# A change to a kernel

A Trainium2 kernel in raw Bass. Each change is traced through the code before it is run; then its result is given, and at the end why.

## The inputs

From the reference program:

~~~python
D_MODEL = 1024
BATCH = 1
SEQ = 256
DEPTH = 2
HEAD_DIM = 64
N_FOX = 6
N_DSA = 5
N_SB = 5
N_IDX_HEADS = 8
IDX_DIM = 64
TOPK_MAX = 256
N_MEM = 256
N_CA_HEADS = 4
CA_HEAD_DIM = 128
D_FF = 2816
ROPE_THETA = 10000.0
Q_BLOCK = 128
NORM_EPS = 1e-6
N_BRANCH = 3
HALF_STEP = 0.5
FGATE_BIAS_OFFSET = 3.0
FOX_W = N_FOX * HEAD_DIM
DSA_W = N_DSA * HEAD_DIM
SB_W = N_SB * HEAD_DIM
CA_W = N_CA_HEADS * CA_HEAD_DIM
IN_SPLITS = (3 * FOX_W, N_FOX, 3 * DSA_W, N_IDX_HEADS * IDX_DIM, IDX_DIM, N_IDX_HEADS, 3 * SB_W, N_BRANCH * D_MODEL)
D_IN = 3 * FOX_W + N_FOX + 3 * DSA_W + N_IDX_HEADS * IDX_DIM + IDX_DIM + N_IDX_HEADS + 3 * SB_W + N_BRANCH * D_MODEL
MIX_WIDTH = D_MODEL
SSD_HEADS = 8
SSD_HEAD_DIM = 64
SSD_INNER = SSD_HEADS * SSD_HEAD_DIM
SSD_GROUPS = 2
SSD_STATE = 128
SSD_CONV = 4
SSD_CHUNK = 256
SSD_XBC = SSD_INNER + 2 * SSD_GROUPS * SSD_STATE
SC_HEADS = 4
SC_HEAD_DIM = 64
SC_WIDTH = SC_HEADS * SC_HEAD_DIM
SC_CONV = 3
NSA_HEADS = 4
NSA_HEAD_DIM = 64
def setup_inputs(seed=0):
    out = dict(first_inputs(seed))
    for name, value in second_inputs(seed + 1).items():
        if name != "x":
            out[name + "_2"] = value
    return out
def setup_inputs(seed=0):
    import zlib
    import numpy as np
    out = dict(_drawn_inputs(seed))
    spreads = {}
    factors = {'ca_norm': 6.855,
     'mem_norm': 6.093,
     'ssd_d_2': 5.052,
     'ssd_norm_w_2': 3.205,
     'cmp_k_pos_2': 64.0,
     'cmp_v_pos_2': 28.475,
     'ffn_norm_w_2': 3.147,
     'ffn_conv_b_2': 3.199,
     'final_norm_w_2': 8.691,
     'ffn2_norm': 3.374}
    for name, (base, spread) in spreads.items():
        noise = np.random.default_rng([zlib.crc32(name.encode()), seed]).standard_normal(out[name].shape)
        drawn = base * np.exp(spread * noise) if base else spread * noise
        out[name] = jnp.asarray(drawn.astype(out[name].dtype))
    for name, factor in factors.items():
        out[name] = (out[name] * factor).astype(out[name].dtype)
    return out
~~~

## The kernel

This version passes the check below. Parts that the changes do not touch are left out, as marked.

~~~python
import numpy as np
import concourse.bass as bass
from concourse import mybir
import itertools
from contextlib import ExitStack
F32 = mybir.dt.float32
I32 = mybir.dt.int32
ALU = mybir.AluOpType
ACT = mybir.ActivationFunctionType
AX = mybir.AxisListType
P = 128
D = 1024
S = 256
T = S // P
C = D // P
# ... lines 16 to 26 left out
N_J = 11
# ... lines 28 to 59 left out
    half = HD // 2
# ... lines 61 to 97 left out
class Banks:
    def __init__(self, n, where):
        self.n, self.where, self.queue = n, where, [(b, None) for b in range(4)]
    def count(self, entries):
        for i in range(entries):
            b, last = self.queue[i]
            if isinstance(last, str):
                self.queue[i] = (b, (last, self.n(last)))
    def oldest(self):
        self.count(1)
        return self.queue[0][1]
    def take(self, kind, releaser="dve_released"):
        b, _ = self.queue.pop(0)
        self.queue.append((b, releaser))
# ... lines 112 to 121 left out
        self.queue = [(b, r) for b, r in self.queue if b < 4]
# ... lines 123 to 125 left out
        self.queue = [(b, None) for b, _ in self.queue]
    def released(self, name="dve_released"):
        return self.n.value(name) + sum(r == name for _, r in self.queue)
def build(nc, io, out, plan, found):
    const_at, _ = constants()
    n_const = sum(w for _, w in const_at.values())
    ctx = ExitStack()
    with ctx:
        ctx.enter_context(nc.allow_non_contiguous_dma(reason="a few broadcast vectors"))
        def sb(name, shape, dt=F32):
            return ctx.enter_context(nc.sbuf_tensor(name, shape, dt))
        ring = [sb(f"ring{r}", [P, SLOT]) for r in range(RING)]
        xT = sb("xT", [P, C, S])
        xg = sb("xg", [P, C, S])
        hT = sb("hT", [P, C, S])
        memN = sb("memN", [P, C, S])
        rbc = sb("rbc", [P, S])
# ... lines 143 to 151 left out
        rows1 = sb("rows1", [P, P])
# ... lines 153 to 156 left out
        b4 = sb("b4", [P, 4, S])
# ... lines 158 to 160 left out
        bank = [ctx.enter_context(nc.psum_tensor(f"bank{i}", [P, 512], F32)) for i in range(8)]
# ... lines 162 to 164 left out
        ident = K("ident")
# ... lines 166 to 223 left out
        final_gain, out_rows = ca(D), ca(T, D)
# ... lines 225 to 246 left out
        sem = {name: ctx.enter_context(nc.semaphore(name)) for name in (
            [f"weights_in{r}" for r in range(RING)]
            + ["ident_in", "x_in0", "x_in1", "consts_in",
               "gains_in", "rows1_in", "rows2_in", "bcast_in",
               "positions_in", "mem_in",
               "down_used",
# ... lines 253 to 287 left out
        def seen(engine, kind):
            i = seen_at.get((engine, kind), 0)
            seen_at[engine, kind] = i + 1
            return bank[where[kind][i]]
# ... lines 292 to 309 left out
        SLOTS2C = [X2[2:4], X2[4:6], X2[6:8]]
        SLOTS2Z = [Z2[0:2], Z2[2:4]]
# ... lines 312 to 325 stand in the diff
            return gains[:, 16 * i + 8 * l + c:16 * i + 8 * l + c + 1]
        def gain2(l, at, c=0):
# ... lines 328 to 356 left out
        class Loader:
            def __init__(self, sp, n):
                self.sp, self.n, self.g, self.used = sp, n, 0, [None] * RING
            def slot(self, used_by):
                last = self.used.pop(0)
                self.used.append(used_by)
                if last:
                    self.sp.wait_ge(sem[last[0]], self.n(*last))
# ... lines 365 to 372 left out
            def down(self, w, l, rows, order=None):
                slots = -(-rows // (2 * P))
                tail = slots - tail_of(slots)
                for k in range(slots):
                    r = self.slot(("down_used", 1) if k < tail else ("acc_done", 4 if k == tail else 0))
                    v = ring[r][:, :].rearrange("p (c n) -> p c n", n=D)
                    first = P * order[2 * k] if order else 2 * P * k
# ... lines 380 to 416 left out
        def _(sp):
# ... lines 418 to 457 left out
            for l in range(DEPTH):
# ... lines 459 to 463 left out
                for half in range(2):
                    r = ld.slot(("cmp_done", 1))
                    v = ring[r][:, :].rearrange("p (j n) -> p j n", n=P)
                    for p0, w in ((0, "cmp_k_w1_2"), (HD, "cmp_v_w1_2")):
                        sp.dma_start(v[p0:p0 + HD, :, :],
# ... lines 469 to 472 left out
                for tiles in SLOTS2Z:
# ... lines 474 to 483 stand in the diff
        def of(g):
# ... lines 485 to 499 left out
        def _(pe):
            n = Counts()
            banks = Banks(n, where)
            slots = Slots(n)
            def free(kind, releaser="dve_released"):
                last = banks.oldest()
                if last:
                    pe.wait_ge(sem[last[0]], last[1])
                return bank[banks.take(kind, releaser)]
            def acc(m):
                return bank[4 + m // 2][:, (m % 2) * S:(m % 2 + 1) * S]
            def up(b, view, a, width, src, first=False, tile=None):
                for k in range(C):
                    if tile is not None and k == C // 2:
                        norm_step(tile - 0.5)
                    if first and k % 2 == 0:
                        pe.wait_ge(sem["xg_ready"], n("xg_ready"))
# ... lines 517 to 526 left out
            def norm_step(tile):
# ... lines 528 to 536 left out
                elif tile == factors_at:
# ... lines 538 to 542 left out
                    for src, a in ((rstd, 0), (rstd2, S)) if two else ((rstd, 0),):
                        for t in range(T):
                            mm = pe.matmul(bank[5][:, a + t * P:a + (t + 1) * P], src[:, t:t + 1].to_broadcast([P, P]),
                                           ident, start=True, stop=True)
# ... lines 547 to 549 left out
            late = [False]
# ... lines 551 to 587 left out
            def down(src, chunks, ready, last_rows=P):
                d = Down(src, range(chunks), last_rows)
                n_slots = -(-chunks // 2)
                first = 2 * (n_slots - tail_of(n_slots))
# ... lines 592 to 616 left out
            def gate_tiles(count):
                for _ in range(count // 2):
# ... lines 619 to 621 left out
                    for j in range(2):
                        b = free("gate_done", "act_released")
                        up(b, view, j * P, P, hT).then_inc(sem["gate_done"], 1)
# ... lines 625 to 651 left out
            def vec_turn(f):
                if f in (16, 18):
# ... lines 654 to 656 left out
                    for g in range(4):
                        mm = pe.transpose(b[:, g * P:(g + 1) * P], rows2[:, l, g, :], ident)
                    mm.then_inc(sem["turn_done"], 1)
            def ffn_s(between=None):
                gu0 = n.value("gu_ready")
                for f in range(EARLY_S):
                    view, loaded = slots.next(2)
                    view = view.rearrange("p (c n) -> p c n", n=S)
                    pe.wait_ge(*loaded)
                    for half in range(2):
                        b = free("up_done", "gu_ready" if half else "dve_released")
                        up(b, view, half * P, P, xg, first=(f == 0 and half == 0), tile=2 * f + half)\
                            .then_inc(sem["up_done"], 1)
                        norm_step(2 * f + half)
                pe.wait_ge(sem["t_ready"], n("t_ready"))
                for f in range(EARLY_S, N_F):
                    slots.next(2)
# ... lines 674 to 684 stand in the diff
                              (a22, t4, ra, 4, False)), snap0)
                    n("snapped", 4)
                    sum_slots.append((slots.loaded, ("product_done", n("product_done", 7)), (slots.r, None)))
                    if between:
                        between(f)
                down_s(PASS, lambda: pe.wait_ge(sem["gu_ready"], gu0 + N_F - 1))
# ... lines 691 to 694 left out
            def products(seven, snap0):
                for a, b_, out_, snap, start in seven:
                    if snap:
                        pe.wait_ge(sem["snapped"], snap0 + snap)
# ... lines 699 to 701 left out
                    mm.then_inc(sem["product_done"], 1)
            def ffn2_s():
                gu0, gate0, snap0 = n.value("gu_ready"), n.value("gate_ready"), n.value("snapped")
                for p, f in enumerate(ORDER2[:EARLY2]):
# ... lines 706 to 708 left out
                    for half in range(2 if f < 21 else 1):
                        b = free("up_done")
                        up(b, view, half * P, P, xg, first=(p == 0 and half == 0)).then_inc(sem["up_done"], 1)
                        norm_step(2 * p + half)
                pe.wait_ge(sem["t_ready"], n("t_ready"))
                for q in range(len(ORDER2) - EARLY2):
# ... lines 715 to 718 left out
                    ra, rb, rc = (bank[k][:, 0:P] for k in SETS[1 - q % 2])
# ... lines 720 to 722 left out
                    if q == 1:
                        pe.wait_ge(sem["dve_released"], banks.released())
                    if q >= 2:
                        pe.wait_ge(sem["gate_ready"], gate0 + EARLY2 + q - 1)
                        pe.wait_ge(sem["snapped"], snap0 + 5 * (q - 1))
# ... lines 728 to 733 left out
                    pe.wait_ge(sem["gate_ready"], gate0 + len(ORDER2) - tiles)
                    pe.wait_ge(sem["snapped"], snap0 + 5 * (last_ - tiles))
                down_s(PASS2, lambda: read(1), lambda: read(0), lambda: pe.wait_ge(sem["gu_ready"], gu0 + len(ORDER2)),
                       ALONE)
# ... lines 738 to 742 left out
            def down_s(passes, first_banks, second_banks=None, all_gu=None, alone=()):
                tg0, pairs_ = n.value("tg_ready"), passes[-1][-1] + 1
                for half in range(2):
# ... lines 746 to 749 left out
                    for js in passes:
                        view, _ = slots.next(2 + 2 * len(alone) if js == passes[-1] else 2)
# ... lines 752 to 758 left out
                        def product(name, where_, part, k):
                            j = js[k]
                            moving = dict(P1=guT[:, 2 * j, 0:P], P2=guT[:, 2 * j + 1, 0:P], P3=guT[:, 2 * j + 1, P:S],
                                          P4=Tg[:, j, 3, :], P5=Tg[:, j, 0, :], P6=Tg[:, j, 1, :], P7=Tg[:, j, 2, :])[name]
                            for m in range(2):
                                mm = pe.matmul(bank[4 * half + where_][:, S * part + P * m:S * part + P * (m + 1)],
                                               stat[name][:, k, P * m:P * (m + 1)], moving,
                                               start=(j == 0 and part == 0 and m == 0), stop=(j == pairs_ - 1),
                                               skip_group_check=True)
                            return mm
# ... lines 769 to 809 left out
                            last[i].then_inc(sem["attn_done"], 1)
# ... lines 811 to 828 left out
                pe.matmul(b[:, S + 8:S + 16], incl, lf[:, 1, :], start=False, stop=True).then_inc(sem["attn_done"], 1)
# ... lines 830 to 833 left out
                pe.wait_ge(sem["dve_released"], banks.released() - T)
# ... lines 835 to 847 left out
                      .then_inc(sem["attn_done"], 1)
# ... lines 849 to 856 left out
                        .then_inc(sem["attn_done"], 1)
# ... lines 858 to 882 left out
                        .then_inc(sem["attn_done"], 1)
# ... lines 884 to 899 left out
                        .then_inc(sem["attn_done"], 1)
# ... lines 901 to 913 left out
                        pe.wait_ge(sem["dve_released"], outputs_kept)
# ... lines 915 to 947 left out
                    pe.wait_ge(sem["dve_released"], queries - 2 + 2 * i)
# ... lines 949 to 954 left out
                        mm.then_inc(sem["attn_done"], 1)
# ... lines 956 to 972 left out
                    mm.then_inc(sem["attn_done"], 1)
                weighed = banks.released() - CA_H
                down(coT, CA_H, lambda k: (sem["dve_released"], weighed + k + 1))
            def mixer2():
                def tiles_of(slots_, kind="proj_done", releaser="dve_released"):
                    for tiles in slots_:
# ... lines 979 to 981 left out
                        for j, (name, i, _) in enumerate(tiles):
                            early = name == "sc" and i < 4
# ... lines 984 to 998 left out
                                mm.then_inc(sem["attn_done"], 1)
# ... lines 1000 to 1011 left out
                pe.wait_ge(sem["dve_released"], banks.released() - 2)
# ... lines 1013 to 1045 left out
                          start=True, stop=True).then_inc(sem["attn_done"], 1)
                for h in range(SSD_H):
                    b = free("attn_done")
                    spread_row(b[:, 0:S], h, 32 * (h % 4), 32, S, True, True).then_inc(sem["attn_done"], 1)
                tiles_of(SLOTS2C[2:3])
                pe.wait_ge(sem["dve_released"], banks.released() - 2)
# ... lines 1052 to 1058 left out
                            mm.then_inc(sem["attn_done"], 1)
# ... lines 1060 to 1065 left out
                    mm.then_inc(sem["attn_done"], 1)
# ... lines 1067 to 1071 left out
                      .then_inc(sem["attn_done"], 1)
# ... lines 1073 to 1078 left out
                                   for h in (2 * i, 2 * i + 1)]).then_inc(sem["attn_done"], 1)
# ... lines 1080 to 1092 left out
                pe.wait_ge(sem["act_released"], banks.released("act_released"))
# ... lines 1094 to 1099 left out
                        .then_inc(sem["attn_done"], 1)
# ... lines 1101 to 1106 left out
                mm.then_inc(sem["attn_done"], 1)
# ... lines 1108 to 1111 left out
                for t in range(T):
                    mm = pe.matmul(b[:, t * P:(t + 1) * P], rstd[:, t:t + 1].to_broadcast([P, P]), ident,
                                   start=True, stop=True)
                mm.then_inc(sem["attn_done"], 1)
                out_.chunk(3)
                scaled = n.value("operand_ready")
                out_.tail(4, lambda k: (sem["operand_ready"], scaled + k - 3))
# ... lines 1119 to 1129 stand in the diff
                    for t in range(T):
                        mm = pe.transpose(acc(m)[:, t * P:(t + 1) * P], x_in[:, t, m * P:(m + 1) * P], ident)
                mm.then_inc(sem["acc_done"], 1)
                n("acc_done")
            pe.wait_ge(sem["rows1_in"], 16 * 5)
# ... lines 1135 to 1141 stand in the diff
                late[0] = True
                proj(UP1)
                for cols in TOK1:
                    tokens(len(cols), sum(w for _, w, _ in cols), hT)
# ... lines 1146 to 1154 left out
            for half in range(2):
                for k in range(2):
                    pe.wait_ge(sem["xg_ready"], n("xg_ready"))
# ... lines 1158 to 1162 left out
                    mm.then_inc(sem["attn_done"], 1)
            norm_step(0)
        @block.scalar
        def _(act):
# ... lines 1167 to 1169 left out
            def norm(order=range(4), two=False):
                for k in order:
                    act.wait_ge(sem["x_ready"], n("x_ready"))
                    ins = act.activation(hT[:, 2 * k:2 * k + 2, :], xT[:, 2 * k:2 * k + 2, :], ACT.Square)
                    for j in range(2 if two else 0):
                        ins = act.activation((a4, b4)[k // 2][:, 2 * (k % 2) + j, :], xT[:, 2 * k + j, :], ACT.Square,
                                             scale=gains[:, 80 + 2 * k + j:81 + 2 * k + j])
                    ins.then_inc(sem["sq_done"], 1)
# ... lines 1178 to 1235 left out
            def ffn_s(between=None):
                def sigmoid(f):
                    act.wait_ge(sem["gate_ready"], n("gate_ready"))
                    act.activation(e4[:, f % 4, :], a4[:, f % 4, :], ACT.Sigmoid).then_inc(sem["gate_sigmoid"], 1)
                for f in range(EARLY_S):
                    if f < EARLY_S - 1:
                        sigmoid(f)
                    n("up_done", 2)
# ... lines 1244 to 1250 stand in the diff
                        if k == 3:
                            sigmoid(f - 1)
                        act.wait_ge(sem["product_done"], p0 + product)
                        act.activation(keep[:, k, :], src, ACT.Copy).then_inc(sem["snapped"], 1)
# ... lines 1255 to 1258 left out
            def ffn2_s(l):
# ... lines 1260 to 1263 left out
                def gate_tap(p):
                    act.wait_ge(sem["gate_ready"], n("gate_ready"))
                    first_tap(e4[:, p % 4, :], a4[:, p % 4, :], p, 0).then_inc(sem["gate_tapped"], 1)
                def up_part(p, tap):
                    if tap == 2:
                        first_tap(ups[:, p % 4, :], b4[:, p % 4, :], p, 1)
                        return
                    c = 66 + 44 * tap + 22 + ORDER2[p]
                    if tap == 1:
                        act.wait_ge(sem["up_convolved"], n.value("up_convolved"))
                        n("up_convolved")
                    act.activation(up_parts[:, tap, :], b4[:, p % 4, :], ACT.Copy, scale=vecs2[:, l, c:c + 1])                       .then_inc(sem["up_tapped"], 1)
                def silu(p):
                    w = min(P, D_FF2 - ORDER2[p] * P)
                    act.wait_ge(sem["conv_done"], n("conv_done"))
# ... lines 1279 to 1298 stand in the diff
                    keep = snaps[p % 2]
                    p0 = n.value("product_done")
                    def snap(k, product, src):
                        if p < len(ORDER2):
# ... lines 1303 to 1312 stand in the diff
                    if q:
                        up_part(p - 1, 1)
                        up_part(p - 1, 0)
                    snap(3, 5, ra)
                    silu(p - 1)
                    if p < len(ORDER2):
                        act.wait_ge(sem["product_done"], p0 + 7)
                        act.activation(b4[:, p % 4, 0:P], ra, ACT.Copy).then_inc(sem["snapped"], 1)
# ... lines 1321 to 1335 left out
            def loads2(l, part):
# ... lines 1337 to 1344 left out
                elif part < 5:
                    tap = part - 1
# ... lines 1347 to 1360 left out
                else:
                    b0 = 16 + 24 * l
                    load(bcast[:, b0:b0 + 8], io["ssd_dt_bias_2"][l].partition_broadcast(P), "bcast_in")
                    load(bcast[:, b0 + 8:b0 + 16], io["ssd_a_log_2"][l].partition_broadcast(P), "bcast_in")
# ... lines 1365 to 1371 stand in the diff
                    act.wait_ge(sem["sin_in"], n("sin_in"))
# ... lines 1373 to 1391 left out
                    act.wait_ge(sem["attn_done"], n("attn_done"))
# ... lines 1393 to 1408 left out
                for j in range(2):
                    for t in range(T):
                        act.wait_ge(sem["gate_done"], n("gate_done"))
                        act.activation(cv[:, t, 2 * P * j:2 * P * (j + 1)], seen("act", "gate_done")[:, 0:2 * P],
                                       ACT.Copy).then_inc(sem["act_released"], 1)
# ... lines 1414 to 1455 left out
        def _(pool):
# ... lines 1457 to 1479 left out
            def turned_sums(js):
# ... lines 1481 to 1487 stand in the diff
                if l == 0:
                    power(mem_rstd[:, :], mem_ms[:, :], 2, "mem_rstd_done")
                turned_sums(range(4, N_J))
                for _ in range(3):
# ... lines 1492 to 1495 left out
            def ffn2_s(l):
                gu0, snap0 = n.value("gu_ready"), n.value("snapped")
                def taps(p):
# ... lines 1499 to 1502 left out
                    pool.wait_ge(sem["up_tapped"], n("up_tapped"))
# ... lines 1504 to 1510 stand in the diff
                    keep = snaps[p % 2]
                    pool.tensor_tensor(b4[:, p % 4, P:S], keep[:, 3, :], keep[:, 1, :], ALU.add)\
                        .then_inc(sem["up_summed"], 1)
                    if due[0][0] <= p - 3:
                        at, j = due.pop(0)
                        pool.wait_ge(sem["gu_ready"], gu0 + at + 1)
# ... lines 1517 to 1519 left out
                for at, j in due:
                    pool.wait_ge(sem["gu_ready"], gu0 + at + 1)
# ... lines 1522 to 1532 left out
        def _(v):
            n = Counts()
            def ts(out_, in_, s1, s2, op0, op1=None):
                if op1 is None:
                    return v.tensor_scalar(out_, in_, s1, None, op0=op0)
                return v.tensor_scalar(out_, in_, s1, s2, op0=op0, op1=op1)
            def tt(out_, a, b, op):
                return v.tensor_tensor(out_, a, b, op)
            def stt(out_, in0, s, in1, op0, op1):
                return v.scalar_tensor_tensor(out_, in0, s, in1, op0=op0, op1=op1)
# ... lines 1543 to 1546 left out
            def boundary(kind, gained, scale=1.0):
                def add_squares(k):
                    v.wait_ge(sem["sq_done"], n("sq_done"))
                    if k:
                        tt(hT[:, 0:2, :], hT[:, 0:2, :], hT[:, 2 * k:2 * k + 2, :], ALU.add)
                        v.drain()
                for k in range(4):
                    xs = xT[:, 2 * k:2 * k + 2, :]
# ... lines 1555 to 1564 stand in the diff
                        .then_inc(sem["xg_ready"], 1)
                    if k:
                        add_squares(k - 1)
                add_squares(3)
                tt(hT[:, 0, :], hT[:, 0, :], hT[:, 1, :], ALU.add).then_inc(sem["sums_ready"], 1)
            def two_factors():
# ... lines 1571 to 1576 left out
                ts(ms[:, :], rstd2[:, :], 1.0 / D, EPS, ALU.mult, ALU.add).then_inc(sem["ms_done"], 1)
# ... lines 1578 to 1580 left out
                v.tensor_copy(topw[:, 0, :], bank[5][:, 0:S])
                v.tensor_copy(rbc[:, :], bank[5][:, S:2 * S])
                v.drain()
# ... lines 1584 to 1591 stand in the diff
            def normed(factors=row_factors):
                factors()
                for k in range(2):
                    tt(hT[:, 4 * k:4 * k + 4, :], xg[:, 4 * k:4 * k + 4, :], spread(4), ALU.mult)\
# ... lines 1596 to 1601 left out
            def rope_angles(part):
# ... lines 1603 to 1620 left out
                else:
                    ts(ang, ang, 3.1415925, -3.1415925, ALU.min, ALU.max).then_inc(sem["sin_in"], 1)
                v.drain()
            ROPE_AT = {8: 0, 9: 1, 12: 2, 13: 3, 18: 4, 19: 5, 20: 6}
            def mem_work(f):
                if f == 8:
                    v.wait_ge(sem["mem_squared"], n("mem_squared", T))
                    ts(mem_ms[:, :], mem_ss[:, :], 1.0 / D, EPS, ALU.mult, ALU.add).then_inc(sem["ms_done"], 1)
# ... lines 1629 to 1654 left out
            def make_sums():
                i = made[0]
                made[0] += 1
                loaded, _, (r, js) = sum_slots[i]
                if i >= 3:
                    v.wait_ge(sem[sum_slots[i - 3][1][0]], sum_slots[i - 3][1][1])
                v.wait_ge(sem[loaded[0]], loaded[1])
                a11, a12, a21, a22 = blocks_up(r) if js is None else blocks_down(r, js)
                s1, s2, s3, s4 = sums_of(i, P, 4) if js is None else sums_of(i, S, js)
                tt(s1, a21, a22, ALU.add)
                tt(s3, a11, a21, ALU.subtract)
                v.drain()
                tt(s2, s1, a11, ALU.subtract)
                v.drain()
                tt(s4, a12, s2, ALU.subtract).then_inc(sem["sums_made"], 1)
            def turn_h():
                for k in range(2):
                    tt(hT[:, 4 * k:4 * k + 4, :], xg[:, 4 * k:4 * k + 4, :], spread(4), ALU.mult)
                v.drain()
                b11, b12, b21, b22 = hT[:, 0:4, 0:P], hT[:, 0:4, P:S], hT[:, 4:8, 0:P], hT[:, 4:8, P:S]
                t1, t2, t3, t4 = (Th[:, k, :, :] for k in range(4))
                tt(t1, b12, b11, ALU.subtract)
                tt(t3, b22, b12, ALU.subtract)
                v.drain()
                tt(t2, b22, t1, ALU.subtract)
                v.drain()
                tt(t4, b21, t2, ALU.subtract).then_inc(sem["t_ready"], 1)
            def ffn_s(between=None):
                def early(f):
                    j = f % 4
                    v.wait_ge(sem["up_done"], n("up_done"))
                    tt(a4[:, j, :], seen("dve", "up_done")[:, 0:S], rbc[:, :], ALU.mult)\
                        .then_inc(sem["dve_released"], 1)
                    v.drain().then_inc(sem["gate_ready"], 1)
                    v.wait_ge(sem["up_done"], n("up_done"))
                    tt(b4[:, j, :], seen("dve", "up_done")[:, 0:S], rbc[:, :], ALU.mult)
                    v.wait_ge(sem["gate_sigmoid"], n("gate_sigmoid"))
# ... lines 1692 to 1707 stand in the diff
                    v.wait_ge(sem["product_done"], p0 + 4)
                    tt(a4[:, j, P:S], keep[:, 2, :], rc, ALU.add)
                    v.wait_ge(sem["product_done"], p0 + 6)
                    tt(a4[:, j, 0:P], keep[:, 0, :], rb, ALU.add).then_inc(sem["gate_ready"], 1)
                    make_sums()
                    v.wait_ge(sem["snapped"], k0 + 4)
# ... lines 1714 to 1718 left out
                    v.wait_ge(sem["product_done"], p0 + 7)
                    tt(guT[:, f, 0:P], a4[:, j, 0:P], ra, ALU.mult).then_inc(sem["gu_ready"], 1)
# ... lines 1721 to 1724 left out
            def boundary_s(kind, gained, scale, rope=False, alone=False, last_products=None):
                squares_at = {0: (), 2: (2,), 1: (1,), 3: (3,)} if alone else {0: (2,), 2: (), 3: (3,), 1: (1,)}
                def add_squares(k):
                    v.wait_ge(sem["sq_done"], n("sq_done"))
                    for first in squares_at[k]:
                        if first:
                            tt(hT[:, 0:2, :], hT[:, 0:2, :], hT[:, 2 * first:2 * first + 2, :], ALU.add)
                            if kind == "two":
                                q = (a4, b4)[first // 2][:, 2 * (first % 2):2 * (first % 2) + 2, :]
                                tt(a4[:, 0:2, :], a4[:, 0:2, :], q, ALU.add)
                            v.drain()
                def half(p):
                    def product(where_, part):
                        return bank[4 * p + where_][:, S * part:S * (part + 1)].rearrange("p (m s) -> p m s", s=P)
# ... lines 1739 to 1759 left out
                        ins.then_inc(sem["x_ready"], 1)
# ... lines 1761 to 1764 left out
                    stt(x11, p2, scale, x11, ALU.mult, ALU.add).then_inc(sem["x_ready"], 1)
                    if alone:
                        stt(x22, product(3, 1), scale, x22, ALU.mult, ALU.add).then_inc(sem["x_ready"], 1)
# ... lines 1768 to 1770 left out
                        v.drain().then_inc(sem["xg_ready"], 2)
# ... lines 1772 to 1775 left out
                            .then_inc(sem["xg_ready"], 1)
# ... lines 1777 to 1795 left out
                tt(hT[:, 0, :], hT[:, 0, :], hT[:, 1, :], ALU.add).then_inc(sem["sums_ready"], 1)
            def col(l, c):
                return vecs2[:, l, c:c + 1]
            def ffn2_s(l):
                def raw(p):
                    v.wait_ge(sem["up_done"], n("up_done"))
                    tt(a4[:, p % 4, :], seen("dve", "up_done")[:, 0:S], rbc[:, :], ALU.mult)\
                        .then_inc(sem["dve_released"], 1)
                    v.drain().then_inc(sem["gate_ready"], 1)
                    if ORDER2[p] < 21:
                        v.wait_ge(sem["up_done"], n("up_done"))
                        tt(b4[:, p % 4, :], seen("dve", "up_done")[:, 0:S], rbc[:, :], ALU.mult)\
                            .then_inc(sem["dve_released"], 1)
                        v.drain().then_inc(sem["up_raw"], 1)
                def conv(p):
                    d, src, c = e4[:, p % 4, :], a4[:, p % 4, :], 66 + ORDER2[p]
                    v.wait_ge(sem["gate_tapped"], n("gate_tapped"))
                    stt(d[:, 1:S], src[:, 0:S - 1], col(l, c + 44), d[:, 1:S], ALU.mult, ALU.add)
                    v.drain()
                    stt(d[:, 2:S], src[:, 0:S - 2], col(l, c), d[:, 2:S], ALU.mult, ALU.add).then_inc(sem["conv_done"], 1)
                def product(p):
                    f = ORDER2[p]
                    w = min(P, D_FF2 - f * P)
                    v.wait_ge(sem["silu_done"], n("silu_done"))
                    if w == P:
                        v.wait_ge(sem["up_convolved"], n("up_convolved"))
                        up_ = ups[:, p % 4, :]
                    else:
# ... lines 1824 to 1846 stand in the diff
                    keep = snaps[p % 2]
                    p0, k0 = n.value("product_done"), n.value("snapped")
                    v.wait_ge(sem["snapped"], k0 + 3)
                    v.wait_ge(sem["product_done"], p0 + 4)
                    tt(a4[:, j, P:S], keep[:, 2, :], rc, ALU.add)
                    v.wait_ge(sem["product_done"], p0 + 6)
                    tt(a4[:, j, 0:P], keep[:, 0, :], rb, ALU.add).then_inc(sem["gate_ready"], 1)
# ... lines 1854 to 1865 left out
                tt(a4[0:w, 0, :], b[0:w, 0:S], rope[0:w, blk, 0, :], ALU.mult).then_inc(sem["dve_released"], 1)
# ... lines 1867 to 1888 left out
            def less_max(p, t, heads, w):
# ... lines 1890 to 1892 left out
                ts(m, m, -1.0, None, ALU.mult).then_inc(sem["exp_in"], 1)
# ... lines 1894 to 1900 left out
                    v.wait_ge(sem["attn_done"], n("attn_done"))
# ... lines 1902 to 1904 left out
                    v.tensor_copy(d[p0:p1, :], b[p0:p1, 0:S]).then_inc(sem["dve_released"], 1)
# ... lines 1906 to 1913 left out
                 .then_inc(sem["dve_released"], 1)
            def place1(name, i, w, b, early):
                dst = DEST1[name][0:w, i, :]
                scale = HD ** -0.5 if name in ("fq", "sq") else 1.0
# ... lines 1918 to 1921 left out
                ins.then_inc(sem["dve_released"], 1)
# ... lines 1923 to 1933 left out
                        ins.then_inc(sem["dve_released"], 1)
                v.drain()
                for h in range(N_SB):
                    v.wait_ge(sem["attn_done"], n("attn_done"))
# ... lines 1938 to 1960 left out
                    v.wait_ge(sem["attn_done"], n("attn_done"))
                    tt(zS[:, h, :], seen("dve", "attn_done")[:, 0:TRI], lbS[:, h, :], ALU.add)\
                        .then_inc(sem["dve_released"], 1)
                v.drain().then_inc(sem["exp_in"], 1)
                v.wait_ge(sem["attn_done"], n("attn_done"))
# ... lines 1966 to 1972 left out
                        v.wait_ge(sem["attn_done"], n("attn_done"))
# ... lines 1974 to 1977 left out
                        ins.then_inc(sem["dve_released"], 1)
# ... lines 1979 to 1983 left out
                        v.wait_ge(sem["attn_done"], n("attn_done"))
# ... lines 1985 to 1987 left out
                            .then_inc(sem["dve_released"], 1)
# ... lines 1989 to 2020 left out
                        v.wait_ge(sem["attn_done"], n("attn_done"))
# ... lines 2022 to 2025 left out
                            .then_inc(sem["dve_released"], 1)
# ... lines 2027 to 2044 left out
                            .then_inc(sem["dve_released"], 1)
# ... lines 2046 to 2060 left out
                        v.wait_ge(sem["attn_done"], n("attn_done"))
                        ts(csc[:, t, 2 * i:2 * i + 2, :], seen("dve", "attn_done")[:, :].rearrange("p (h k) -> p h k", h=2),
                           P ** -0.5, None, ALU.mult).then_inc(sem["dve_released"], 1)
# ... lines 2064 to 2101 left out
                    ins.then_inc(sem["dve_released"], 1)
# ... lines 2103 to 2137 left out
                            v.wait_ge(sem["attn_done"], n("attn_done"))
# ... lines 2139 to 2141 left out
                                .then_inc(sem["dve_released"], 1)
# ... lines 2143 to 2162 left out
                v.wait_ge(sem["attn_done"], n("attn_done"))
                b = seen("dve", "attn_done")
                v.tensor_copy(hid[:, :, :], b[:, 0:32].rearrange("p (i n) -> p i n", n=16)).then_inc(sem["dve_released"], 1)
# ... lines 2166 to 2172 left out
                v.wait_ge(sem["attn_done"], n("attn_done"))
# ... lines 2174 to 2180 left out
                v.wait_ge(sem["attn_done"], n("attn_done"))
# ... lines 2182 to 2344 left out
~~~

## The check

Each version is built for the chip and then run in the instruction-level simulator with its race detector on. The run must end, and the outputs must be finite and agree with the reference within bounds. A version can fail by a data race, a semaphore race, a deadlock, NaN or inf, wrong values, a read of memory that it has not written, or a refusal by the build. The simulator fills memory that was never written with NaN and refuses most reads of bytes that still belong to an earlier tile.

## Change 1, to the kernel above

~~~diff
--- before.py
+++ after.py
@@ -312,14 +312,14 @@
         OUT2 = (4, 5, 6, 7, 0, 1, 2, 3)
         TOK2 = [(Z_DT, 8, 0), (Z_VS, HD, 8), (Z_VW, HD, 8 + HD), (Z_NG, 12, 8 + 2 * HD)]
         EARLY = 4
-        EARLY_S = 3
+        EARLY_S = 2
         N_F = D_FF // P
         SETS = ((4, 2, 3), (5, 6, 7))
         PASS = ((0,), (1, 2), (3, 4), (5, 6), (7, 8), (9, 10))
         PASS2 = ((0,), (1, 2), (3, 4), (5, 6), (7, 8), (9,))
         ALONE = ((20, P), (21, D_FF2 % P))
-        ORDER2 = (0, 1, 2, 3, 21) + tuple(range(4, 21))
-        EARLY2 = 5
+        ORDER2 = (0, 1, 21) + tuple(range(2, 21))
+        EARLY2 = 3
         DOWN_P = (("P1", 0, 0), ("P6", 0, 1), ("P7", 1, 0), ("P4", 1, 1), ("P5", 2, 0), ("P3", 2, 1), ("P2", 3, 0))
         def gain(name, l, c=0):
             i = ("ffn1", "mix", "ca", "mem", "ffn2").index(name)
@@ -474,10 +474,13 @@
                     ld.cols(io["w_in_2"], l, tile_parts(tiles), ("gate_done", len(tiles)))
                 ld.down(io["w_out_2"], l, D, OUT2)
                 ld.ffn2_s(io["ffn_w_up_2"], io["ffn_w_down_2"], l)
-            for t in range(T):
-                sp.wait_ge(sem["out_ready"], T + t + 1)
-                sp.dma_start(out[0, t * P:(t + 1) * P, :], out_rows[:, t, :]).then_inc(sem["out_stored"], 16)
-            sp.wait_ge(sem["out_stored"], 16 * T)
+            for half in range(2):
+                for t in range(T):
+                    sp.wait_ge(sem["out_ready"], T * half + t + 1)
+                    o, r = (w.rearrange("p (a h n) -> p a h n", h=2, n=S)
+                            for w in (out[0, t * P:(t + 1) * P, :], out_rows[:, t, :]))
+                    sp.dma_start(o[:, :, half, :], r[:, :, half, :]).then_inc(sem["out_stored"], 16)
+            sp.wait_ge(sem["out_stored"], 2 * 16 * T)
         def sharing(heads):
             groups = [(h, h + 2) for h in range(heads) if h % 4 < 2]
             return [tuple(h for h in g if h < heads) for g in groups]
@@ -674,11 +677,12 @@
                     a11, a12, a21, a22 = blocks_up(slots.r)
                     i = len(sum_slots)
                     s1, s2, s3, s4 = sums_of(i, P, 4)
-                    ra, rb, rc = (bank[k][:, 0:P] for k in SETS[f % 2])
+                    ra, rb, rc = (bank[k][:, 0:P] for k in SETS[1 - f % 2])
                     b11, b12, b21, b22 = hT[:, 0:4, 0:P], hT[:, 0:4, P:S], hT[:, 4:8, 0:P], hT[:, 4:8, P:S]
                     t1, t2, t3, t4 = (Th[:, k, :, :] for k in range(4))
                     pe.wait_ge(sem["sums_made"], i + 1)
-                    pe.wait_ge(sem["gu_ready"], gu0 + f - 1)
+                    if f > EARLY_S:
+                        pe.wait_ge(sem["gu_ready"], gu0 + f - 1)
                     snap0 = n.value("snapped")
                     products(((a11, b11, ra, 0, True), (s1, t1, rc, 0, True), (s2, t2, ra, 1, False),
                               (s4, b22, rc, 2, False), (s3, t3, ra, 3, False), (a12, b21, rb, 0, True),
@@ -1119,11 +1123,10 @@
                 n("operand_ready", 4)
             layer = [0]
             pe.wait_ge(sem["ident_in"], 16)
+            pe.wait_ge(sem["gains_in"], 16)
+            b = free("attn_done")
+            pe.transpose(b[:, 0:16], rows1[0:16, :], ident[0:16, 0:16]).then_inc(sem["attn_done"], 1)
             for k in range(4):
-                if k == 2:
-                    pe.wait_ge(sem["gains_in"], 16)
-                    b = free("attn_done")
-                    pe.transpose(b[:, 0:16], rows1[0:16, :], ident[0:16, 0:16]).then_inc(sem["attn_done"], 1)
                 if k % 2 == 0:
                     pe.wait_ge(sem[f"x_in{k // 2}"], 16)
                 for m in (2 * k, 2 * k + 1):
@@ -1135,7 +1138,7 @@
             b = free("attn_done")
             pe.transpose(b[:, 0:P], rows1[:, :], ident).then_inc(sem["attn_done"], 1)
             for l in range(DEPTH):
-                late[0] = l > 0
+                late[0] = True
                 ffn_s(mem_turn if l == 0 else None)
                 if l == 0:
                     pe.wait_ge(sem["consts_in"], 16)
@@ -1244,7 +1247,7 @@
                     seen("act", "up_done")
                     seen("act", "up_done")
                 for f in range(EARLY_S, N_F):
-                    ra, _, rc = (bank[k][:, 0:P] for k in SETS[f % 2])
+                    ra, _, rc = (bank[k][:, 0:P] for k in SETS[1 - f % 2])
                     keep = snaps[f % 2]
                     p0 = n.value("product_done")
                     for k, (product, src) in enumerate(((1, ra), (2, rc), (3, ra), (5, ra))):
@@ -1279,20 +1282,15 @@
                     act.activation(a4[0:w, p % 4, :], e4[0:w, p % 4, :], ACT.Silu).then_inc(sem["silu_done"], 1)
                     if w < P:
                         act.activation(b4[0:w, p % 4, :], e4[w:2 * w, p % 4, :], ACT.Copy).then_inc(sem["up_moved"], 1)
-                for p in range(EARLY2):
+                for p in range(EARLY2 - 1):
                     gate_tap(p)
-                    if ORDER2[p] < 21:
-                        act.wait_ge(sem["up_raw"], n("up_raw"))
-                        for tap in (2, 1, 0):
-                            up_part(p, tap)
-                        n("up_done", 2)
-                        seen("act", "up_done")
-                        seen("act", "up_done")
-                    else:
-                        n("up_done")
-                        seen("act", "up_done")
-                    if p:
-                        silu(p - 1)
+                    act.wait_ge(sem["up_raw"], n("up_raw"))
+                    for tap in (2, 1, 0):
+                        up_part(p, tap)
+                for _ in range(2 * EARLY2 - 1):
+                    n("up_done")
+                    seen("act", "up_done")
+                silu(0)
                 for p in range(EARLY2, len(ORDER2) + 1):
                     q = p - EARLY2
                     ra, _, rc = (bank[k][:, 0:P] for k in SETS[1 - q % 2])
@@ -1303,10 +1301,11 @@
                             act.wait_ge(sem["product_done"], p0 + product)
                             act.activation(keep[:, k, :], src, ACT.Copy).then_inc(sem["snapped"], 1)
                     snap(0, 1, ra)
-                    if q:
-                        gate_tap(p - 1)
+                    gate_tap(p - 1)
                     snap(1, 2, rc)
-                    if q:
+                    if q == 0:
+                        silu(p - 2)
+                    else:
                         act.wait_ge(sem["up_summed"], n("up_summed"))
                         up_part(p - 1, 2)
                     snap(2, 3, ra)
@@ -1365,7 +1364,11 @@
                     dv = io["ssd_d_2"][l].rearrange("(i two) -> two i", two=2)
                     for k in range(2):
                         load(bcast[HD * k:HD * (k + 1), b0 + 16:b0 + 20], dv[k].partition_broadcast(HD), "bcast_in")
-            norm()
+            for k in range(4):
+                act.wait_ge(sem["x_ready"], n("x_ready"))
+                b = bank[4 + k][:, :].rearrange("p (c s) -> p c s", s=S)
+                act.activation(xT[:, 2 * k:2 * k + 2, :], b, ACT.Copy)
+                act.activation(hT[:, 2 * k:2 * k + 2, :], b, ACT.Square).then_inc(sem["sq_done"], 1)
             for l in range(DEPTH):
                 ffn_s(mem_squares if l == 0 else None)
                 if l == 0:
@@ -1481,7 +1484,7 @@
                 for j in js:
                     pool.wait_ge(sem["gu_ready"], n("gu_ready", 2))
                     turned_sum(j)
-                    n("snapped", 4 * 19 if j == N_J - 1 else 0)
+                    n("snapped", 4 * (N_F - EARLY_S) if j == N_J - 1 else 0)
             for l in range(DEPTH):
                 power(rstd[:, :], ms[:, :], 2)
                 turned_sums(range(4))
@@ -1504,7 +1507,7 @@
                     pool.tensor_tensor(d[:, 2:S], d[:, 2:S], up_parts[:, 0, 0:S - 2], ALU.add)                        .then_inc(sem["up_convolved"], 1)
                 for p in range(EARLY2 - 1):
                     taps(p)
-                due = [(2 * j + 1 if j < 2 else 2 * j + 2, j) for j in range(PASS2[-1][-1] + 1)]
+                due = [(ORDER2.index(2 * j + 1), j) for j in range(PASS2[-1][-1] + 1)]
                 for p in range(EARLY2, len(ORDER2)):
                     q = p - EARLY2
                     pool.wait_ge(sem["snapped"], snap0 + 5 * q + 4)
@@ -1555,10 +1558,14 @@
                     b = bank[4 + k][:, :].rearrange("p (c s) -> p c s", s=S)
                     v.wait_ge(sem["acc_done"], n("acc_done"))
                     if kind == "turned":
-                        ins = v.tensor_copy(xs, b)
-                    else:
-                        ins = stt(xs, b, scale, xs, ALU.mult, ALU.add)
-                    ins.then_inc(sem["x_ready"], 1)
+                        ts(xg[:, 2 * k, :], b[:, 0, :], gained(2 * k), None, ALU.mult)
+                        ts(xg[:, 2 * k + 1, :], b[:, 1, :], gained(2 * k + 1), None, ALU.mult)\
+                            .then_inc(sem["xg_ready"], 1)
+                        v.drain().then_inc(sem["x_ready"], 1)
+                        if k:
+                            add_squares(k - 1)
+                        continue
+                    stt(xs, b, scale, xs, ALU.mult, ALU.add).then_inc(sem["x_ready"], 1)
                     v.drain()
                     ts(xg[:, 2 * k, :], xT[:, 2 * k, :], gained(2 * k), None, ALU.mult)
                     ts(xg[:, 2 * k + 1, :], xT[:, 2 * k + 1, :], gained(2 * k + 1), None, ALU.mult)\
@@ -1584,8 +1591,10 @@
             def row_means():
                 v.wait_ge(sem["mean_summed"], n("mean_summed"))
                 ts(ms[:, :], bank[4][:, 0:T], 1.0 / D, EPS, ALU.mult, ALU.add).then_inc(sem["ms_done"], 1)
-            def row_factors():
+            def row_factors(between=None):
                 row_means()
+                if between:
+                    between()
                 v.wait_ge(sem["rstd_spread"], n("rstd_spread"))
                 v.tensor_copy(rbc[:, :], bank[5][:, 0:S])
                 v.drain()
@@ -1692,16 +1701,14 @@
                     tt(a4[:, j, :], a4[:, j, :], e4[:, j, :], ALU.mult)
                     v.drain()
                     tt(guT[:, f, :], a4[:, j, :], b4[:, j, :], ALU.mult).then_inc(sem["gu_ready"], 1)
-                row_factors()
+                row_factors(make_sums)
+                turn_h()
                 early(0)
-                turn_h()
-                make_sums()
                 early(1)
                 make_sums()
-                early(2)
                 for f in range(EARLY_S, N_F):
                     j = f % 4
-                    ra, rb, rc = (bank[k][:, 0:P] for k in SETS[f % 2])
+                    ra, rb, rc = (bank[k][:, 0:P] for k in SETS[1 - f % 2])
                     keep = snaps[f % 2]
                     p0, k0 = n.value("product_done"), n.value("snapped")
                     v.wait_ge(sem["snapped"], k0 + 3)
@@ -1824,23 +1831,16 @@
                         v.wait_ge(sem["up_moved"], n("up_moved"))
                         up_ = b4[0:w, p % 4, :]
                     tt(guT[0:w, f, :], a4[0:w, p % 4, :], up_, ALU.mult).then_inc(sem["gu_ready"], 1)
-                row_factors()
+                row_factors(make_sums)
                 raw(0)
                 turn_h()
                 raw(1)
                 conv(0)
+                raw(2)
+                conv(1)
                 make_sums()
-                raw(2)
                 product(0)
-                conv(1)
-                raw(3)
-                product(1)
                 conv(2)
-                make_sums()
-                raw(4)
-                product(2)
-                conv(3)
-                conv(4)
                 for p in range(EARLY2, len(ORDER2)):
                     j, q = p % 4, p - EARLY2
                     _, rb, rc = (bank[k][:, 0:P] for k in SETS[1 - q % 2])
~~~

### Trace

1. The hunks, in order.
- Constants: EARLY_S 3 to 2. ORDER2 becomes (0, 1, 21, 2..20). EARLY2 5 to 3.
- SP stores: `out` goes in four DMAs, semaphore `out_stored`.
- PE ffn_s: the set index becomes `1 - f % 2`, and the `gu_ready` wait is dropped at f=2.
- PE start: the gains transpose moves ahead of the x transposes (bank 0, `attn_done`).
- `late[0] = True` for layer 0.
- ACT ffn_s: set index.
- ACT ffn2_s: the early part and q=0 are rearranged.
- ACT start: reads banks 4..7 directly, writes xT and hT.
- Pool: `snapped` count, and the `due` list.
- DVE `turned` boundary: reads PSUM for xg, and a drain raises `x_ready`.
- DVE row_factors: a `between` hook.
- DVE ffn_s and ffn2_s: order of the early work, and the set index.

2. Stores. `out_ready` is awaited at T*half+t+1 = 1, 2, 3, 4, where the old waits were T+t+1 = 3, 4. The splits are [P, 2, 2, 256] on both sides, selecting disjoint columns. The final wait is 2*16*2 = 64 for four DMAs of 16. The lines that raise `out_ready` per half are left out, so the meaning of values 1 and 2 stays unseen.

3. Start. DVE multiplies bank 4+k into xg, then `v.drain().then_inc(sem["x_ready"], 1)`. ACT waits for it, then reads the same bank twice, and `sq_done` rides on the second read. The two engines therefore never touch one bank together. PE next writes bank 4 for the mean only after `sums_ready`, which follows `add_squares(3)`. That closes the banks. The gains copy on DVE, and whether a drain follows it, is in left-out lines. The old code had a drain between x's copy and the first gained read. This remains an open risk.

4. Norm steps with fewer tiles. Could `factors_at` lie past the last early tile? The ring has four banks (`range(4)`). In the old code tile 4 needed tile 0's release, which DVE gave only after row_factors. So the factors step already had to come by tile 3. Four tiles, 0..3, still reach it.

5. ffn_s early part.
- DVE: row_factors with make_sums (sum 0, f=2), turn_h, early(0), early(1), make_sums (sum 1, f=3).
- PE at f=2 waits for `t_ready` and `sums_made`, then uses SETS[1] = (5, 6, 7). Bank 5 was read into rbc before turn_h, so `t_ready` covers it.
- ACT does sigmoid(0) early and sigmoid(1) within f=2 at k=3, after snaps of products 1, 2, 3. Those need nothing from early(1), so there is no cycle.
- PE at f=3 uses SETS[0] = (4, 2, 3) and waits for gu0+2. Both early tiles are then consumed, so banks 2 and 3 are free of up tiles.

6. Middle trip, f=10: SETS[1], wait gu0+9, meaning tiles 0..8 are done. The previous user of (5, 6, 7) is f=8, covered. f=11 uses SETS[0] and waits gu0+10, which covers f=9.

7. Last trips and what follows. Old parity: f=21 gave SETS[1] = (5, 6, 7), and f=20 gave SETS[0] = (4, 2, 3). New parity: f=20 gives SETS[1-0] = (5, 6, 7), and f=21 gives SETS[1-1] = SETS[0], so ra, rb, rc = banks 4, 2, 3. After the loop comes the unchanged line `down_s(PASS, lambda: pe.wait_ge(sem["gu_ready"], gu0 + N_F - 1))`. N_F is 22, so this waits for gu0+21, meaning tiles 0..20. In the old code that released banks 2 and 3, whose last user was f=20. Now their last user is f=21, whose `gu_ready` is gu0+22.

8. Does down_s write those banks first? Its target is `bank[4 * half + where_]`, so half 0 uses banks 0..3. DOWN_P sends P5 and P3 to bank 2 and P2 to bank 3, with `start=` true for P5's first matmul at j=0, part 0, m=0. DVE for f=21 reads rc (bank 3) in `tt(a4[:, j, P:S], keep[:, 2, :], rc, ALU.add)` and rb (bank 2) in `tt(a4[:, j, 0:P], keep[:, 0, :], rb, ALU.add)`, the latter after product 6. Both come after DVE raised gu0+21.

9. Could another wait cover it?
- Sums: DVE makes 2 before the loop and one per trip. Trip f=19 makes the 20th (for f=21), and trip f=20 makes the sums of the first down pass. PASS[0] = (0,) therefore does not need a sum from trip f=21.
- Tg for j=0 comes from Pool after two `gu_ready`, long before.
- Snaps by ACT order ACT's reads, not DVE's.
- `pe.wait_ge(sem["gu_ready"], gu0 + f - 1)` at f=21 gives only gu0+20.
- The waits inside down_s are partly left out, but the lambda handed over as `first_banks` is the one meant for these banks.

Nothing printed orders PE's writes to banks 2 and 3 after DVE's reads. The Trainium skill (PSUM) says a TensorE write and a VectorE read on one bank and quadrant at once collide, and that software must guard by bank × quadrant. Overwriting before the read would also change values, but the missing order is itself a race for the detector.

10. ffn2_s, for comparison. There are 19 product trips. The last, q=18, uses SETS[1], and q=17 uses SETS[0]. `read(1)` for half 0 covers q=17. The old count of 17 trips was also odd, so parity holds. The ffn_s count went from 19 to 20, which is why only it breaks.

11. ffn2_s early part. `up_done` advances by 2*3-1 = 5, matching 2+2+1 tiles. Convs and silus run 0, 1, 2 in the same order: silu(0) early, then silu(1) and silu(2) at q=0. conv(2) waits for gate_tap(2), which ACT issues after snap(0). That needs only PE's first product, with sums and `t_ready` already raised. No cycle is found. At p=6 Pool rewrites b4 slot 2 after ACT's gate_tap(5), which follows DVE's trip 5. If the left-out loop does product(p-2), tile 21's read comes in trip 4, before it.

12. Pool. `due` is (1, 0), (4, 1), (6, 2) .. (20, 9). Entry 0 fires at p=4 with wait gu0+2. Entry 9 is left for the tail loop, so the list never empties inside. `4 * (N_F - EARLY_S)` = 80 equals ACT's 4 snaps over 20 trips.

13. Weighing. The fault met first is in layer 0's first feed-forward: PE opens the down products in banks 2 and 3 guarded by gu0+21, while among the `gu_ready` values only gu0+22 covers DVE's reads of tile 21 from those banks. It lacks an order on every schedule. The gains drain is only an unseen possibility. The forecast is a PSUM data race.

Verdict before the run: it fails with a data race (chance of passing: 6 in 100).

### Result

The version failed with a data race.

~~~text
PsumBankConflict: PSUM bank conflict (core 0): PE WRITE(bank2) and the earlier DVE READ(bank2) both use PSUM bank 2, partitions 0-31, and nothing orders them: the earlier instruction is DVE instruction #247 and engine PE is only synchronized with DVE instructions through #244.
Prior Instruction I-14669 : DVE TensorTensor wait:S[product_done]>=139 out=[dt.float32@a4_set+256:[[1024, 128], [1, 128]]] in=[dt.float32@topw_set:[[512, 128], [1, 128]], dt.float32@bank2_set:[[512, 128], [1, 128]]] op=AluOpType.add  update:S[gate_ready]++1
Current Instruction I-1857 :  PE Matmult out=[dt.float32@bank2_set:[[512, 128], [1, 128]]] in=[dt.float32@gates_set:[[6144, 128], [1, 128]], dt.float32@arena_set+4096:[[11100, 128], [1, 128]]] start_tensor_calc=True stop_tensor_calc=False tile_size=(128, 128) tile_position=(0, 0) 
~~~

## Trying a fix

Steps 7 to 9 found this. The DVE read waits for `product_done>=139`, which is 7 * 19 + 6: trip f=21, layer 0, `rb` in bank 2. PE is synchronized only through DVE #244, short of #247. The first down pass needs `gu0 + N_F`, which also covers bank 3.

~~~diff
--- before.py
+++ after.py
@@ -692,5 +692,5 @@
                     if between:
                         between(f)
-                down_s(PASS, lambda: pe.wait_ge(sem["gu_ready"], gu0 + N_F - 1))
+                down_s(PASS, lambda: pe.wait_ge(sem["gu_ready"], gu0 + N_F))
                 banks.all_free()
                 n("gate_ready", N_F)
~~~

DVE raises `gu0 + N_F` after its reads of banks 2 and 3 for f=21 and after its wait for all four snaps, so ACT's reads are covered too. A deadlock looks unlikely: DVE needs only PE products issued before `down_s`, and sum 21 waits for sum 18's products; the load of its slot rests on left-out lines. A second fault in the second feed-forward or the unseen gains copy remains possible, but passing is likelier. Chance of passing: 82 in 100.

The patched version passed the check.

The pass confirms that the added order is enough; the patched version was not run on a chip. It cures the fault with somewhat more order than needed. "The first down pass needs `gu0 + N_F`" is too strong: f=21's `gate_ready` follows both DVE reads, and DVE's wait for `k0 + 3` ahead of them already covers ACT's read of bank 3. PE gives up overlapping the first down products with tile 21's final multiplies. The slot-load argument was a guess at left-out lines.

## Why change 1 failed

A wait counted as "all but the last tile" protects only the banks that the last tile does not use. Before the change, `SETS[f % 2]` put f=21 on (5, 6, 7) and f=20 on (4, 2, 3), so the wait covered the last user of banks 2 and 3.

A chip is exposed too. The Trainium skill's PSUM page says that a TensorE write and a VectorE read on one bank and quadrant at once raise PSUM_COLLISION and that nothing arbitrates; whether they overlap on silicon is not run.

The trace in hindsight. Steps 7 and 8 decided it, and both hold. The recount agrees with 20 trips, 80 snaps and 22 entries in `ORDER2`. Step 2 (`out_ready`), step 3 (gains drain), step 4 (`factors_at`), step 9 (inner waits of `down_s`) and step 11 (where product(p-2) stands) rested on left-out lines. The failing run confirms step 9: no hidden wait ordered the read. The patched version keeps the store split, the direct bank reads and the `ffn2_s` order, so the check accepts those, the gains copy included; for the chip this settles nothing.

To carry over. When a change alters the number of trips or the parity of alternating PSUM bank sets, recompute which set the last trip uses, and compare it with the hard-coded "all but the last" wait before the next phase writes those banks.
